# Rescheduling the tail of the differential attention phase: output-projection fills spread over later steps, and the head-norm Ln/Exp work moved into the attention loop

A Trainium2 kernel in raw Bass, reviewed for correctness before it was run.

## The reference

~~~python
import math
import jax, jax.numpy as jnp
from jax import lax
import numpy as np
D_MODEL = 1024
BATCH = 1
SEQ = 512
DEPTH = 1
HEAD_DIM = 64
FOX_HEADS = 8
FOX_WIDTH = FOX_HEADS * HEAD_DIM
DIFF_HEADS = 4
DIFF_QK_DIM = 64
DIFF_V_DIM = 2 * DIFF_QK_DIM
DIFF_WIDTH = DIFF_HEADS * DIFF_V_DIM
MIX_WIDTH = FOX_WIDTH + DIFF_WIDTH
D_FF = ((8 * D_MODEL + 767) // 768) * 256
BLOCK_Q = 128
EPS = 1e-6
NEG_INF = -1e30
SPLIT_SIZES = (
    FOX_WIDTH,
    FOX_WIDTH,
    FOX_WIDTH,
    FOX_HEADS,
    2 * DIFF_HEADS * DIFF_QK_DIM,
    2 * DIFF_HEADS * DIFF_QK_DIM,
    DIFF_WIDTH,
)
IN_WIDTH = sum(SPLIT_SIZES)
def rms_norm(x, g):
    xf = x.astype(jnp.float32)
    y = xf * lax.rsqrt(jnp.mean(xf * xf, axis=-1, keepdims=True) + EPS)
    return (y * g.astype(jnp.float32)).astype(x.dtype)
def alibi_slopes(n):
    return 2.0 ** (-8.0 * jnp.arange(1, n + 1, dtype=jnp.float32) / n)
def fox_attention(q, k, v, log_f):
    b, h, s_len, d = q.shape
    scale = 1.0 / math.sqrt(d)
    c = jnp.cumsum(log_f, axis=-1)
    pos = jnp.arange(s_len)
    def one_block(i):
        t0 = i * BLOCK_Q
        qb = lax.dynamic_slice_in_dim(q, t0, BLOCK_Q, axis=2)
        cb = lax.dynamic_slice_in_dim(c, t0, BLOCK_Q, axis=2)
        tq = t0 + jnp.arange(BLOCK_Q)
        sc = jnp.einsum('bhqd,bhkd->bhqk', qb, k).astype(jnp.float32) * scale
        sc = sc + (cb[..., :, None] - c[..., None, :])
        sc = jnp.where(pos[None, :] <= tq[:, None], sc, NEG_INF)
        p = jax.nn.softmax(sc, axis=-1)
        return jnp.einsum('bhqk,bhkd->bhqd', p.astype(v.dtype), v)
    out = lax.map(one_block, jnp.arange(s_len // BLOCK_Q))
    return jnp.transpose(out, (1, 2, 0, 3, 4)).reshape(b, h, s_len, d)
def diff_attention(q, k, v, lam, slopes):
    b, h, _, s_len, d = q.shape
    dv = v.shape[-1]
    scale = 1.0 / math.sqrt(d)
    pos = jnp.arange(s_len)
    def one_block(i):
        t0 = i * BLOCK_Q
        qb = lax.dynamic_slice_in_dim(q, t0, BLOCK_Q, axis=3)
        tq = t0 + jnp.arange(BLOCK_Q)
        sc = jnp.einsum('bhcqd,bhckd->bhcqk', qb, k).astype(jnp.float32) * scale
        dist = (tq[:, None] - pos[None, :]).astype(jnp.float32)
        sc = sc - slopes[:, None, None, None] * dist
        sc = jnp.where(pos[None, :] <= tq[:, None], sc, NEG_INF)
        p = jax.nn.softmax(sc, axis=-1)
        a = p[:, :, 0] - lam * p[:, :, 1]
        return jnp.einsum('bhqk,bhkd->bhqd', a.astype(v.dtype), v)
    out = lax.map(one_block, jnp.arange(s_len // BLOCK_Q))
    return jnp.transpose(out, (1, 2, 0, 3, 4)).reshape(b, h, s_len, dv)
def first_inputs(seed: int = 0) -> dict:
    key = jax.random.key(seed)
    ks = jax.random.split(key, 16)
    f32 = jnp.float32
    nrm = lambda k, shape, s: jax.random.normal(k, shape, f32) * s
    x = jax.random.normal(ks[0], (BATCH, SEQ, D_MODEL), f32)
    mix_norm_g = 1.0 + nrm(ks[1], (DEPTH, D_MODEL), 0.02)
    w_in = nrm(ks[2], (DEPTH, D_MODEL, IN_WIDTH), D_MODEL ** -0.5)
    b_forget = 3.0 + nrm(ks[3], (DEPTH, FOX_HEADS), 0.5)
    lambda_q1 = nrm(ks[4], (DEPTH, DIFF_QK_DIM), 0.1)
    lambda_k1 = nrm(ks[5], (DEPTH, DIFF_QK_DIM), 0.1)
    lambda_q2 = nrm(ks[6], (DEPTH, DIFF_QK_DIM), 0.1)
    lambda_k2 = nrm(ks[7], (DEPTH, DIFF_QK_DIM), 0.1)
    diff_norm_g = 1.0 + nrm(ks[8], (DEPTH, DIFF_V_DIM), 0.02)
    w_out = nrm(ks[9], (DEPTH, MIX_WIDTH, D_MODEL), MIX_WIDTH ** -0.5)
    ffn_norm_g = 1.0 + nrm(ks[10], (DEPTH, D_MODEL), 0.02)
    w_gate = nrm(ks[11], (DEPTH, D_MODEL, D_FF), D_MODEL ** -0.5)
    w_up = nrm(ks[12], (DEPTH, D_MODEL, D_FF), D_MODEL ** -0.5)
    w_down = nrm(ks[13], (DEPTH, D_FF, D_MODEL), D_FF ** -0.5)
    final_norm_g = 1.0 + nrm(ks[14], (D_MODEL,), 0.02)
    return {"x": x, "mix_norm_g": mix_norm_g, "w_in": w_in, "b_forget": b_forget,
            "lambda_q1": lambda_q1, "lambda_k1": lambda_k1,
            "lambda_q2": lambda_q2, "lambda_k2": lambda_k2,
            "diff_norm_g": diff_norm_g, "w_out": w_out, "ffn_norm_g": ffn_norm_g,
            "w_gate": w_gate, "w_up": w_up, "w_down": w_down,
            "final_norm_g": final_norm_g}
def first_block(x, mix_norm_g, w_in, b_forget, lambda_q1, lambda_k1, lambda_q2,
              lambda_k2, diff_norm_g, w_out, ffn_norm_g, w_gate, w_up, w_down,
              final_norm_g):
    b, s_len, _ = x.shape
    slopes = alibi_slopes(DIFF_HEADS)
    offsets = list(np.cumsum(SPLIT_SIZES)[:-1])
    for l in range(DEPTH):
        h = rms_norm(x, mix_norm_g[l])
        proj = jnp.einsum('bsd,de->bse', h, w_in[l])
        fq, fk, fv, flog, dq, dk, dv = jnp.split(proj, offsets, axis=-1)
        to_heads = lambda t: jnp.transpose(t.reshape(b, s_len, FOX_HEADS, HEAD_DIM), (0, 2, 1, 3))
        log_f = jax.nn.log_sigmoid(flog.astype(jnp.float32) + b_forget[l].astype(jnp.float32))
        log_f = jnp.transpose(log_f, (0, 2, 1))
        fox_out = fox_attention(to_heads(fq), to_heads(fk), to_heads(fv), log_f)
        fox_out = jnp.transpose(fox_out, (0, 2, 1, 3)).reshape(b, s_len, FOX_WIDTH)
        qk_heads = lambda t: jnp.transpose(t.reshape(b, s_len, DIFF_HEADS, 2, DIFF_QK_DIM), (0, 2, 3, 1, 4))
        dv_h = jnp.transpose(dv.reshape(b, s_len, DIFF_HEADS, DIFF_V_DIM), (0, 2, 1, 3))
        lam_init = 0.8 - 0.6 * math.exp(-0.3 * l)
        lam = (jnp.exp(jnp.sum(lambda_q1[l].astype(jnp.float32) * lambda_k1[l].astype(jnp.float32)))
               - jnp.exp(jnp.sum(lambda_q2[l].astype(jnp.float32) * lambda_k2[l].astype(jnp.float32)))
               + lam_init)
        diff_out = diff_attention(qk_heads(dq), qk_heads(dk), dv_h, lam, slopes)
        diff_out = rms_norm(diff_out, diff_norm_g[l]) * (1.0 - lam_init)
        diff_out = jnp.transpose(diff_out, (0, 2, 1, 3)).reshape(b, s_len, DIFF_WIDTH)
        mixed = jnp.concatenate([fox_out, diff_out], axis=-1)
        x = x + jnp.einsum('bse,ed->bsd', mixed, w_out[l])
        h = rms_norm(x, ffn_norm_g[l])
        g = jnp.einsum('bsd,df->bsf', h, w_gate[l])
        u = jnp.einsum('bsd,df->bsf', h, w_up[l])
        x = x + jnp.einsum('bsf,fd->bsd', jax.nn.silu(g) * u, w_down[l])
    return rms_norm(x, final_norm_g)
GRID_W = 64
NA_HEADS = 8
NA_HEAD_DIM = 64
D_ATTN = NA_HEADS * NA_HEAD_DIM
NA_KH = 8
NA_KW = 16
Q_BLOCK_W = 16
K_BLOCK_W = 2 * NA_KW
N_COL_BLOCKS = GRID_W // Q_BLOCK_W
CONV_CH = 512
CONV_K = 31
D_FF_2 = 2816
FFN_CONV_K = 3
D_IN = 3 * D_ATTN + 2 * CONV_CH + 2 * D_MODEL
NEG = -1e30
def _rmsnorm(x, g):
    xf = x.astype(jnp.float32)
    y = xf * lax.rsqrt(jnp.mean(xf * xf, axis=-1, keepdims=True) + EPS)
    return (y * g.astype(jnp.float32)).astype(x.dtype)
def _layernorm(x, g, b):
    xf = x.astype(jnp.float32)
    mu = jnp.mean(xf, axis=-1, keepdims=True)
    var = jnp.mean(jnp.square(xf - mu), axis=-1, keepdims=True)
    y = (xf - mu) * lax.rsqrt(var + EPS)
    return (y * g.astype(jnp.float32) + b.astype(jnp.float32)).astype(x.dtype)
def _dwconv_centred(x, w, b):
    k = w.shape[0]
    pad = k // 2
    y = lax.conv_general_dilated(
        x, w[:, None, :].astype(x.dtype), window_strides=(1,), padding=[(pad, pad)],
        dimension_numbers=("NWC", "WIO", "NWC"), feature_group_count=x.shape[-1])
    return y + b.astype(x.dtype)
def _neighbourhood_attention(q, k, v, rpb):
    bsz, s, h, dh = q.shape
    rows = s // GRID_W
    kh = min(NA_KH, rows)
    scale = NA_HEAD_DIM ** -0.5
    qg = q.reshape(bsz, rows, GRID_W, h, dh)
    kg = k.reshape(bsz, rows, GRID_W, h, dh)
    vg = v.reshape(bsz, rows, GRID_W, h, dh)
    col = jnp.arange(GRID_W)
    col_start = jnp.clip(col - NA_KW // 2, 0, GRID_W - NA_KW)
    blk_start = jnp.minimum(col_start[jnp.arange(N_COL_BLOCKS) * Q_BLOCK_W],
                            GRID_W - K_BLOCK_W)
    key_col = blk_start[:, None] + jnp.arange(K_BLOCK_W)
    q_col = col.reshape(N_COL_BLOCKS, Q_BLOCK_W)
    cs = col_start.reshape(N_COL_BLOCKS, Q_BLOCK_W)
    kc = key_col[:, None, :]
    in_win = (kc >= cs[..., None]) & (kc < cs[..., None] + NA_KW)
    col_off = jnp.clip(kc - q_col[..., None] + NA_KW - 1, 0, 2 * NA_KW - 2)
    rpb_col = rpb.astype(jnp.float32)[:, :, col_off]
    mask = in_win[None, None, :, :, None, :]
    def one_row(r):
        rs = jnp.clip(r - kh // 2, 0, rows - kh)
        q_r = lax.dynamic_index_in_dim(qg, r, axis=1, keepdims=False)
        q_r = q_r.reshape(bsz, N_COL_BLOCKS, Q_BLOCK_W, h, dh)
        k_r = lax.dynamic_slice_in_dim(kg, rs, kh, axis=1)[:, :, key_col]
        v_r = lax.dynamic_slice_in_dim(vg, rs, kh, axis=1)[:, :, key_col]
        row_off = rs + jnp.arange(kh) - r + NA_KH - 1
        bias = jnp.take(rpb_col, row_off, axis=1).transpose(0, 2, 3, 1, 4)
        sc = jnp.einsum("bnqhd,bknjhd->bhnqkj", q_r, k_r).astype(jnp.float32) * scale
        sc = jnp.where(mask, sc + bias[None], NEG)
        p = jax.nn.softmax(sc.reshape(bsz, h, N_COL_BLOCKS, Q_BLOCK_W, kh * K_BLOCK_W), axis=-1)
        p = p.reshape(sc.shape).astype(v.dtype)
        o = jnp.einsum("bhnqkj,bknjhd->bnqhd", p, v_r)
        return o.reshape(bsz, GRID_W, h * dh)
    out = lax.map(one_row, jnp.arange(rows))
    return out.transpose(1, 0, 2, 3).reshape(bsz, s, h * dh)
def second_inputs(seed: int = 0) -> dict:
    key = jax.random.key(seed)
    ks = jax.random.split(key, 20)
    n = jax.random.normal
    f32 = jnp.float32
    L = DEPTH
    return {
        "x": n(ks[0], (BATCH, SEQ, D_MODEL), f32),
        "norm1_g": 1.0 + 0.05 * n(ks[1], (L, D_MODEL), f32),
        "w_in": n(ks[2], (L, D_MODEL, D_IN), f32) * D_MODEL ** -0.5,
        "b_in": 0.01 * n(ks[3], (L, D_IN), f32),
        "rpb": 0.1 * n(ks[4], (L, NA_HEADS, 2 * NA_KH - 1, 2 * NA_KW - 1), f32),
        "w_na_out": n(ks[5], (L, D_ATTN, D_MODEL), f32) * D_ATTN ** -0.5,
        "conv_dw_w": n(ks[6], (L, CONV_K, CONV_CH), f32) * CONV_K ** -0.5,
        "conv_dw_b": 0.01 * n(ks[7], (L, CONV_CH), f32),
        "conv_ln_g": 1.0 + 0.05 * n(ks[8], (L, CONV_CH), f32),
        "conv_ln_b": 0.01 * n(ks[9], (L, CONV_CH), f32),
        "w_conv_out": n(ks[10], (L, CONV_CH, D_MODEL), f32) * CONV_CH ** -0.5,
        "w_out": n(ks[11], (L, D_MODEL, D_MODEL), f32) * D_MODEL ** -0.5,
        "norm2_g": 1.0 + 0.05 * n(ks[12], (L, D_MODEL), f32),
        "w_up": n(ks[13], (L, D_MODEL, 2 * D_FF_2), f32) * D_MODEL ** -0.5,
        "ffn_dw_w": n(ks[14], (L, FFN_CONV_K, 2 * D_FF_2), f32) * FFN_CONV_K ** -0.5,
        "ffn_dw_b": 0.01 * n(ks[15], (L, 2 * D_FF_2), f32),
        "w_down": n(ks[16], (L, D_FF_2, D_MODEL), f32) * D_FF_2 ** -0.5,
        "norm_f_g": 1.0 + 0.05 * n(ks[17], (D_MODEL,), f32),
    }
def second_block(x, norm1_g, w_in, b_in, rpb, w_na_out, conv_dw_w, conv_dw_b, conv_ln_g,
              conv_ln_b, w_conv_out, w_out, norm2_g, w_up, ffn_dw_w, ffn_dw_b, w_down,
              norm_f_g):
    bsz, s, _ = x.shape
    splits = np.cumsum([D_ATTN, D_ATTN, D_ATTN, CONV_CH, CONV_CH, D_MODEL]).tolist()
    for l in range(DEPTH):
        h = _rmsnorm(x, norm1_g[l])
        z = h @ w_in[l] + b_in[l]
        q, k, v, c_a, c_b, g_a, g_b = jnp.split(z, splits, axis=-1)
        qh = q.reshape(bsz, s, NA_HEADS, NA_HEAD_DIM)
        kh = k.reshape(bsz, s, NA_HEADS, NA_HEAD_DIM)
        vh = v.reshape(bsz, s, NA_HEADS, NA_HEAD_DIM)
        br_a = _neighbourhood_attention(qh, kh, vh, rpb[l]) @ w_na_out[l]
        u = c_a * jax.nn.sigmoid(c_b)
        u = _dwconv_centred(u, conv_dw_w[l], conv_dw_b[l])
        u = jax.nn.silu(_layernorm(u, conv_ln_g[l], conv_ln_b[l]))
        br_b = u @ w_conv_out[l]
        merged = jax.nn.sigmoid(g_a) * br_a + jax.nn.sigmoid(g_b) * br_b
        x = x + merged @ w_out[l]
        h2 = _rmsnorm(x, norm2_g[l])
        up = _dwconv_centred(h2 @ w_up[l], ffn_dw_w[l], ffn_dw_b[l])
        gate, val = jnp.split(up, 2, axis=-1)
        x = x + (jax.nn.gelu(gate, approximate=False) * val) @ w_down[l]
    return _rmsnorm(x, norm_f_g)
def setup_inputs(seed=0):
    out = dict(first_inputs(seed))
    for name, value in second_inputs(seed + 1).items():
        if name != "x":
            out[name + "_2"] = value
    return out
def reference(
    x, mix_norm_g, w_in, b_forget, lambda_q1, lambda_k1, lambda_q2, lambda_k2, diff_norm_g,
    w_out, ffn_norm_g, w_gate, w_up, w_down, final_norm_g, norm1_g_2, w_in_2, b_in_2, rpb_2,
    w_na_out_2, conv_dw_w_2, conv_dw_b_2, conv_ln_g_2, conv_ln_b_2, w_conv_out_2, w_out_2,
    norm2_g_2, w_up_2, ffn_dw_w_2, ffn_dw_b_2, w_down_2, norm_f_g_2,
):
    x = first_block(
        x, mix_norm_g, w_in, b_forget, lambda_q1, lambda_k1, lambda_q2, lambda_k2, diff_norm_g,
        w_out, ffn_norm_g, w_gate, w_up, w_down, final_norm_g,
    )
    return second_block(
        x, norm1_g_2, w_in_2, b_in_2, rpb_2, w_na_out_2, conv_dw_w_2, conv_dw_b_2, conv_ln_g_2,
        conv_ln_b_2, w_conv_out_2, w_out_2, norm2_g_2, w_up_2, ffn_dw_w_2, ffn_dw_b_2, w_down_2,
        norm_f_g_2,
    )
_drawn_inputs = setup_inputs
def setup_inputs(seed=0):
    import zlib
    import numpy as np
    out = dict(_drawn_inputs(seed))
    spreads = {}
    factors = {'lambda_k1': 2.77,
     'lambda_q2': 2.911,
     'diff_norm_g': 4.305,
     'ffn_norm_g': 3.79,
     'b_in_2': 7.908,
     'rpb_2': 7.176,
     'conv_dw_b_2': 8.0,
     'conv_ln_g_2': 2.676,
     'conv_ln_b_2': 21.683,
     'ffn_dw_b_2': 7.623}
    for name, (base, spread) in spreads.items():
        noise = np.random.default_rng([zlib.crc32(name.encode()), seed]).standard_normal(out[name].shape)
        drawn = base * np.exp(spread * noise) if base else spread * noise
        out[name] = __import__('jax').numpy.asarray(drawn.astype(out[name].dtype))
    for name, factor in factors.items():
        out[name] = (out[name] * factor).astype(out[name].dtype)
    return out
~~~

## The kernel before

This version passed the check below.

Parts that the change does not touch are left out, as marked.

~~~python
from contextlib import ExitStack
import numpy as np
import concourse.bass as bass
from concourse import mybir
F32 = mybir.dt.float32
F32R = mybir.dt.float32r
BF16 = mybir.dt.bfloat16
I32 = mybir.dt.int32
ALU = mybir.AluOpType
ACT = mybir.ActivationFunctionType
AX = mybir.AxisListType.X
P = 128
S = 512
D = 1024
KD = D // P
TC = S // P
FF = 2816
KF = FF // P
HD = 64
EPS = 1e-6
NEG = -1e30
UNIT = 1024
LAM_INIT = 0.2
GRID = 64
ROWS = S // GRID
RH, CW = 8, 16
RPR, RPC = 2 * RH - 1, 2 * CW - 1
TAPS = 31
WIN = 48
def plan_units():
# ... lines 31 to 33 left out
    FOX_Q, FOX_K, FOX_V, DQ, DK, DV = 0, 512, 1024, 1544, 2056, 2568
# ... lines 35 to 53 left out
    NQ, NK, NV, CA, CB, GA, GB = 0, 512, 1024, 1536, 2048, 2560, 3584
# ... lines 55 to 78 left out
VECS = [("conv_dw_w_2", 4 * TAPS), ("ffn_dw_w_2", 3 * 2 * KF), ("ffn_dw_b_2", 2 * KF), ("b_in_2", 36),
# ... lines 80 to 92 left out
def program(nc, d):
    units, marks = plan_units()
    NU = len(units)
# ... lines 96 to 100 left out
    XH = at("XH", 0, [P, KD, S], F32R)
    XL = at("XL", 16384, [P, KD, S], F32R)
    YF = at("YF", 0, [P, KD, S], F32)
    OUT = at("OUT", 16384, [P, TC, D], F32)
    WH = at("WH", 32768, [P, 4, UNIT], F32R)
    WL = at("WL", 49152, [P, 4, UNIT], F32R)
    RAW = at("RAW", 65536, [P, 2, UNIT], F32)
    X = at("X", 73728, [P, KD, S], F32)
    T = at("T", 90112, [P, 4, 520], F32)
    R = at("R", 98432, [P, S], F32)
    RP = at("RP", 100480, [P, S], F32)
    SS = at("SS", 102528, [P, 2, S], F32)
    SQ = at("SQ", 106624, [P, 2, S], F32)
# ... lines 114 to 120 left out
    PR = at("PR", 117760, [P, 4, S], F32)
    BVB = at("BVB", 102528, [P, S], F32)
    HH = at("HH", 117760, [P, KF, S], F32R)
    HL = at("HL", 117760 + 45056, [P, KF, S], F32R)
    BIG = 125952
    XTM = at("XTM", BIG, [P, TC, D], F32)
    MH = at("MH", BIG, [P, KD, S], F32R)
    ML = at("ML", BIG + 16384, [P, KD, S], F32R)
    def heads_memory(tag, o):
        return dict(VH=at("VH" + tag, o, [P, TC, S], F32R), VL=at("VL" + tag, o + 8192, [P, TC, S], F32R),
                    QH=at("QH" + tag, o + 16384, [P, 2, S], F32R), QL=at("QL" + tag, o + 20480, [P, 2, S], F32R),
                    KH=at("KH" + tag, o + 24576, [P, 2, S], F32R), KL=at("KL" + tag, o + 28672, [P, 2, S], F32R),
                    PTH=at("PTH" + tag, o + 32768, [P, TC, S], F32R), PTL=at("PTL" + tag, o + 40960, [P, TC, S], F32R))
    M1 = heads_memory("1", BIG + 32768)
    ODR = at("ODR", BIG + 8192, [P, 4, S], F32)
    ODN = at("ODN", BIG + 24576, [P, 4, S], F32)
    OF = [RP[:, :], SS[:, 1, :], SQ[:, 1, :], R[:, :]]
    CR = at("CR", BIG + 81920, [P, S], F32R)
    TRI = at("TRI", BIG + 65536, [P, 896], F32R)
    LFH = at("LFH", BIG + 65536 + 3584, [P, TC, P], F32R)
    LFL = at("LFL", BIG + 65536 + 5632, [P, TC, P], F32R)
    CT = at("CT", BIG + 73728, [P, S], F32R)
    STG = at("STG", BIG + 73728 + 2048, [P, 896], F32)
    ROWV = at("ROWV", 117760, [P, 4, P], F32)
    WFR = at("WFR", 119808, [P, KD, 8], F32)
    WFH = at("WFH", 120064, [P, KD, 8], F32R)
    WFL = at("WFL", 120320, [P, KD, 8], F32R)
    Z = at("Z", 120576, [P, 4, TC * 8], F32)
    LAMV = at("LAMV", 121088, [P, 4, HD], F32)
    MKS = at("MKS", 100480, [P, 4, 384], F32)
    FLR = at("FLR", 122112, [P, S], F32)
    KC = at("KC", BIG + 83968, [P, 384], F32)
    NAH = at("NAH", BIG, [P, 4, S], F32R)
    NAL = at("NAL", BIG + 8192, [P, 4, S], F32R)
    BN = at("BN", BIG + 16384, [P, 8, WIN * ROWS], F32)
    BNR = at("BNR", BIG + 70144, [P, ROWS, 8, WIN], F32)
    UW = 544
    UO = 16
    U = at("U", BIG + 28672, [P, 4, UW], F32)
    M2 = heads_memory("2", BIG + 37376)
    SG = at("SG", BIG + 37376, [P, 2 * KD, S], F32)
    LSQ = at("LSQ", BIG + 70144, [P, 2, S], F32)
    LSUM = at("LSUM", BIG + 70144 + 4096, [P, S], F32)
    LR = at("LR", BIG + 70144 + 6144, [P, S], F32)
    CH = at("CH", BIG + 28672, [P, 4, S], F32R)
    CL = at("CL", BIG + 78336, [P, 4, S], F32R)
    MH2 = at("MH2", BIG - 8192, [P, KD, S], F32R)
    ML2 = at("ML2", BIG + 8192, [P, KD, S], F32R)
    IDF = tiny("IDF", [P, P], F32)
    ONE = tiny("ONE", [P, P], F32)
    IDB = tiny("IDB", [P, P], BF16)
    CMB = tiny("CMB", [P, P], BF16)
    NMB = tiny("NMB", [P, 3, 384], BF16)
    VEC = tiny("VEC", [P, n_vec], F32)
    SELF = tiny("SELF", [P, 12], F32)
    SEL = tiny("SEL", [P, 12], F32R)
    BFG = tiny("BFG", [P, 8], F32)
    NM = tiny("NM", [P, 4], F32)
    RS = tiny("RS", [P, 4], F32)
    RI = tiny("RI", [P, 4], F32)
    RT = tiny("RT", [P, TC], F32)
    LAM = tiny("LAM", [P, 8], F32)
    GG = tiny("GG", [P, 8], F32)
    B8 = tiny("B8", [P, 4], F32)
    GD = tiny("GD", [P, 1], F32)
    QC = tiny("QC", [P, 1], F32)
    QI = tiny("QI", [P, 2], I32)
    BT = tiny("BT", [P, 1], F32)
    RPP = at("RPP", BIG + 79872, [P, GRID], F32)
    CST = at("CST", BIG + 79360, [P, P], F32)
    POS = at("POS", BIG + 32768 + 7680, [P, S], F32)
    CZ = [[at("CZ00", 100480, [P, S], F32), at("CZ01", 104576, [P, S], F32)],
          [at("CZ10", 106624, [P, S], F32), at("CZ11", 108672, [P, S], F32)]]
    SHIFT = 56
    scratch = nc.dram_tensor("rpb_shifted", [8, 8 * RPR, SHIFT], F32, kind="Internal").ap()
    Y = [SQ[:, 0, :], SQ[:, 1, :], R[:, :], SS[:, 0, :]]
    RN2 = SS[:, 1, :]
    PS = ctx.enter_context(nc.psum_tensor("PS", [P, 8, S], F32))
    ACC, SCO, TRB, OB = 0, 2, 4, 6
    NB = 2
# ... lines 201 to 203 left out
    def sem(name):
        sems[name] = ctx.enter_context(nc.semaphore(name))
# ... lines 206 to 294 left out
    TL = {}
# ... lines 296 to 302 left out
    UN = {"fox0": 0, "v1": 2, "foxf": 6, "v2": 14, "difff": 18, "out1": 28, "ffn1": marks["ffn1"],
# ... lines 304 to 379 left out
    def _(pool):
# ... lines 381 to 407 left out
        def lo_part(n, s, width=UNIT):
            u = 4 * n + s
            pool.wait_ge(w_hi, u + 1)
            if not (isinstance(n, int) and n == 0):
                pool.wait_ge(w_used, u - 3)
            pool.tensor_tensor(WL[:, s, 0:width], RAW[:, s % 2, 0:width], WH[:, s, 0:width].bitcast(F32),
# ... lines 414 to 429 left out
    NA_KEYS = [(0, 2), (0, 3), (1, 4), (2, 4)]
    def family(kind):
        if kind == "diff":
            sc = [(hd, comp, qb) for hd in range(4) for qb in range(4) for comp in range(2)]
            tr = [(hd, qb) for hd in range(4) for qb in range(4)]
            ready_after = {2 * i + 1: i for i in range(16)}
        else:
            sc = [(hd, hd % 2, qb) for hd in range(8) for qb in range(4)]
            tr = [(hd, qb) for hd in range(8) for qb in range(4)]
            ready_after = {i: i for i in range(32)}
        return sc, tr, ready_after
    FAM = {"fox": dict(mem=M1, fill="foxf", s0=0, t0=0, o0=0),
           "diff": dict(mem=M1, fill="difff", s0=32, t0=32, o0=8),
           "na": dict(mem=M2, fill="naf", s0=64, t0=48, o0=12)}
    N_SCORES = 32
    def fill_plan(kind):
        items = []
        def add(what, idx, a, unit, s0, s1, ends=True, part=0):
            items.append(dict(what=what, idx=idx, a=a, unit=unit, s0=s0, s1=s1, ends=ends, part=part))
        a, u = TL[FAM[kind]["fill"]], UN[FAM[kind]["fill"]]
        qk_steps = [(max(4 * f - 1, 0), 4 * f + 2) for f in range(8)]
        if kind == "fox":
            for f in range(8):
                add("qk", f, a + f, u + f, *qk_steps[f])
            for i in range(3):
                add("v", i, TL["v2"] + i, UN["v2"], N_SCORES + i, N_SCORES + i, False, PT0["v2"] + i + 1)
        elif kind == "na":
            for f in range(6):
                add("qk", f, a + f, u + f, *qk_steps[f])
            for c in range(6):
                s0 = N_SCORES - 8 + 2 * c
                add("gb", c, TL["gates_b"] + c, UN["gates_b"] + c, s0, min(s0 + 1, N_SCORES + 2))
        else:
            order = [("qk", 0, 0, 2), ("qk", 1, 3, 6), ("qk", 2, 7, 9), ("qk", 3, 10, 12), ("oa", 0, 13, 13),
                     ("oa", 1, 14, 14), ("qk", 4, 15, 18), ("qk", 5, 19, 22), ("oa", 2, 23, 24), ("oa", 3, 25, 26),
                     ("oa", 4, 27, 28), ("oa", 5, 29, 31), ("oa", 6, 32, 33), ("oa", 7, 34, 35)]
            for what, idx, s0, s1 in order:
                ends = what == "qk" or idx % 2 == 1
                add(what, idx, a, u, s0, s1, ends, PT0["difff"] + idx // 2 + 1)
                a += 1
                u += ends
        return items
    def fills_done(kind, step):
        return [it for it in fill_plan(kind) if it["s1"] == step]
    def fill_chunks(it, step, n):
        k = it["s1"] - it["s0"] + 1
        i = step - it["s0"]
        return range(n * i // k, n * (i + 1) // k)
    def gate_place(c):
        return KD + 2 * c if c < 4 else KD + 1 + 2 * (c - 4)
    def init_bank(c):
        return (3, 4, 5, 6, 7, 3, 4, 5)[c]
    def early_bank(s):
        return (ACC, ACC + 1, OB, OB + 1)[s]
    def keys_of(kind, qb):
        return NA_KEYS[qb] if kind == "na" else (0, qb + 1)
    def pair_index(kind, hd):
        return hd if kind == "diff" else hd // 2
    def slot_free(kind, i):
        t0 = FAM[kind]["t0"]
        if i < 4:
            return t0
        return t0 + ((i - 4) // 2 + 1 if kind == "diff" else i - 3)
    def parity_of_filler(kind, f):
        return (f // 2 + 1) % 2
    @block.tensor
    def _(pe):
# ... lines 497 to 500 left out
        def need_acc(a):
            if not (isinstance(a, int) and a < 2):
                pe.wait_ge(acc_free, a - 1)
        def fm_chunks(n, s, bank, k0, ks, bh, bl, start, stop, ncols=P, c0=0):
            for k in ks:
                w0 = k * ncols + c0
                ins = mm3(PS[:, ACC + bank, :], WH[:, s, w0:w0 + P], WL[:, s, w0:w0 + P],
                          bh[:, k0 + k, :], bl[:, k0 + k, :], start and k == ks[0], stop and k == ks[-1])
            return ins
        def fm_tile(n, s, a, bh=XH, bl=XL, bank=None):
# ... lines 511 to 593 left out
        def attention(kind):
# ... lines 595 to 629 left out
            def transposes(j):
# ... lines 631 to 636 left out
                i = [k for k, v in ready_after.items() if v == j][0]
                slot = (s0 + i - (1 if kind == "diff" else 0)) % 4
                for k in range(k1 - k0):
                    ins = pe.transpose(PS[:, TRB + g % 2, k * P:(k + 1) * P], PR[:, slot, k * P:(k + 1) * P], IDF[:, :])
                ins.then_inc(tr_ready, 1)
            def pv(hd):
                g = o0 + hd
                pe.wait_ge(ptl_done, t0 + 4 * hd + 4)
                if kind == "diff" and hd >= 2:
                    pe.wait_ge(od_sum, hd - 1)
                elif g >= 2:
                    pe.wait_ge(o_free, g - 1)
                vc = slice(hd * P, hd * P + P) if kind == "diff" else slice((hd // 2) * P, (hd // 2) * P + P)
                for n, kc in enumerate((1, 0, 2, 3) if kind == "na" else range(4)):
                    qs = [qb for qb in range(4) if keys_of(kind, qb)[0] <= kc < keys_of(kind, qb)[1]]
                    if len(qs) == 1:
                        qs = [qs[0] - 1] + qs
                    q = slice(0, S) if n == 0 else slice(qs[0] * P, (qs[-1] + 1) * P)
                    ins = mm3(PS[:, OB + g % 2, q], mem["VH"][:, kc, vc], mem["VL"][:, kc, vc],
                              mem["PTH"][:, kc, q], mem["PTL"][:, kc, q], n == 0, n == 3)
                ins.then_inc(pv_ready, 1)
            def odsum(hd):
                pe.wait_ge(od_sq, hd + 1)
                g = o0 + hd
                pe.matmul(PS[:, OB + g % 2, :], ONE[:, :], SQ[:, 0, :], start=True, stop=True).then_inc(od_ps, 1)
            n = len(sc)
            odq = []
            for i in range(n + 4):
                if i < n:
                    scores(i)
                for hd in odq:
                    odsum(hd)
                odq = []
                if i - 4 in ready_after and ready_after[i - 4] % 4 == 3:
                    hd = ready_after[i - 4] // 4
                    pv(hd)
                    if kind == "diff":
                        odq = [hd]
                for it in fill_plan(kind):
                    if not it["s0"] <= i <= it["s1"]:
                        continue
                    if it["what"] == "v":
                        v_tile("v2", it["idx"])
                        continue
                    u, bank = it["unit"], it["a"] % 2
                    if i == it["s0"]:
                        pe.wait_ge(w_lo, u + 1)
                        need_acc(it["a"])
                    if it["what"] == "oa":
                        ks = fill_chunks(it, i, 4)
                        ins = fm_chunks(u // 4, u % 4, bank, 0, ks, MH, ML, i == it["s0"], i == it["s1"], 256,
                                        P * (it["idx"] % 2))
                    else:
                        ks = fill_chunks(it, i, KD)
                        ins = fm_chunks(u // 4, u % 4, bank, 0, ks, XH, XL, i == it["s0"], i == it["s1"])
                    if i == it["s1"]:
                        ins.then_inc(w_used if it["ends"] else part_ready, 1)
                if i - 2 in ready_after:
                    transposes(ready_after[i - 2])
            for hd in odq:
                odsum(hd)
        attention("fox")
        for i in range(3, 8):
            v_tile("v2", i)
        pe.wait_ge(oh_done, 8)
        pe.wait_ge(o_free, 8)
        attention("diff")
        def mixed_ready(k):
            pe.wait_ge(oh_done, 8 + k + 1)
            pe.wait_ge(o_free, 8 + k + 1)
        def half_units(name, bh, bl, k0=0, hook=None, chunk_ready=None):
            for c in range(0, 8, 2):
                u, a = UN[name] + c // 2, TL[name] + c
                pe.wait_ge(w_lo, u + 1)
                if c == 0:
                    need_acc(a)
# ... lines 713 to 808 left out
    def _(act):
        def hi_part(n, s, width=UNIT):
# ... lines 811 to 814 left out
            act.activation(WH[:, s, 0:width], RAW[:, s % 2, 0:width], ACT.Copy).then_inc(w_hi, 1)
        def hi_next(u):
            if u + 4 < NU:
                hi_part(u // 4 + 1, u % 4, units[u + 4][2] * units[u + 4][4])
        def rstd(dst, k, scale, psum):
            if k == 1:
                act.wait_ge(ss_done, KD)
            else:
                act.wait_ge(norm_ps, k - 1)
            act.activation(dst, psum, ACT.Ln, bias=BT[:, 0:1], scale=scale).then_inc(ln_done, 1)
            act.wait_ge(ln_done, k)
            act.activation(dst, dst, ACT.Exp, scale=-0.5).then_inc(r_ready, 1)
        def tile_t(a, n=S):
            return T[:, a % 4, 4:4 + n]
        def gain_and_square(a, c, gain, sq0, i):
            act.activation(XH[:, c, :], X[:, c, :], ACT.Copy, scale=gain).then_inc(act_done, 1)
            if i >= 2:
                act.wait_ge(ss_done, sq0 + i - 1)
# ... lines 833 to 849 left out
        def v_parts(name, mem, n_pv, hook=None):
            if n_pv:
                act.wait_ge(pv_ready, n_pv)
            for i in range(8):
# ... lines 854 to 859 left out
                if i % 4 == 3:
                    hi_next(UN[name] + 2 * (i // 4))
                    hi_next(UN[name] + 2 * (i // 4) + 1)
        def qk_part(kind, a, par, i, bias=None):
            buf = FAM[kind]["mem"]["QH" if i % 2 == 0 else "KH"]
            act.wait_ge(acc_free, a + 1)
            if bias is None:
                act.activation(buf[:, par, :], tile_t(a), ACT.Copy).then_inc(act_done, 1)
            else:
                act.activation(buf[:, par, :], tile_t(a), ACT.Identity, bias=bias).then_inc(act_done, 1)
        def na_bias(i, pair):
            return B8[:, pair:pair + 1] if i % 2 == 0 else vcol("b_in_2", 4 + pair)
# ... lines 872 to 874 left out
        for i in range(2):
            hi_next(UN["fox0"] + i)
            qk_part("fox", TL["fox0"] + i, 0, i)
        def gate_logs(i):
            if i == 3:
                act.wait_ge(fl_step, 2)
                act.activation(LAM[:, 2:4], LAM[:, 0:2], ACT.Exp).then_inc(fl_act, 1)
                act.wait_ge(fl_step, 8)
                act.activation(Z[:, 2, :], Z[:, 1, :], ACT.Exp, scale=-1.0).then_inc(fl_act, 1)
                act.wait_ge(fl_act, 2)
                act.activation(Z[:, 2, :], Z[:, 2, :], ACT.Ln, bias=1.0).then_inc(fl_act, 1)
            if i == 6:
                act.wait_ge(cum_ps, 1)
                act.wait_ge(cr_dve, 1)
                act.activation(CR[0:8, :], PS[0:8, TRB + 1, :], ACT.Copy).then_inc(cr_act, 1)
                act.activation(CT[32:40, :], PS[32:40, TRB + 1, :], ACT.Copy).then_inc(cr_act, 1)
        v_parts("v1", M1, 0, gate_logs)
        def gate_part(c):
            a = TL["gates_b"] + c
            act.wait_ge(acc_free, a + 1)
            act.activation(SG[:, gate_place(c), :], tile_t(a), ACT.Identity,
                           bias=vcol("b_in_2", 28 + c)).then_inc(act_done, 1)
        def attention(kind):
            f = FAM[kind]
            sc, tr, ready_after = family(kind)
            mem, s0, t0, o0 = f["mem"], f["s0"], f["t0"], f["o0"]
            n = len(sc)
            norm_q = []
            for i in range(n + 5):
                if i < n:
                    hd, half, qb = sc[i]
                    g = s0 + i
                    k0, k1 = keys_of(kind, qb)
                    w = (k1 - k0) * P
                    act.wait_ge(max_ready, g + 1)
                    if slot_free(kind, i):
                        act.wait_ge(tr_ready, slot_free(kind, i))
                    src = PR[:, g % 4, 0:w] if kind == "na" else PS[:, SCO + g % 2, 0:w]
                    act.activation(PR[:, g % 4, 0:w], src, ACT.Exp, scale=-1.0 if kind == "na" else 1.0, bias=NM[:, g % 4:g % 4 + 1],
                                   accum_out=RS[:, g % 4:g % 4 + 1]).then_inc(exp_ready, 1)
                if i - 3 in ready_after:
                    j = ready_after[i - 3]
                    hd, qb = tr[j]
                    g = t0 + j
                    k0, k1 = keys_of(kind, qb)
                    act.wait_ge(tr_ready, g + 1)
                    if o0 + hd > 0:
                        act.wait_ge(pv_ready, o0 + hd)
                    act.activation(mem["PTH"][:, k0:k1, qb * P:(qb + 1) * P],
                                   PS[:, TRB + g % 2, 0:(k1 - k0) * P].rearrange("p (k q) -> p k q", q=P),
                                   ACT.Copy).then_inc(pth_done, 1)
                for it in fills_done(kind, i):
                    fl = it["idx"]
                    if it["what"] == "qk":
                        bias = na_bias(fl, fl // 2 + 1) if kind == "na" else None
                        qk_part(kind, it["a"], parity_of_filler(kind, fl), fl, bias)
                    elif it["what"] == "gb":
                        gate_part(fl)
                    if it["ends"]:
                        hi_next(it["unit"])
                for hd in norm_q:
                    act.wait_ge(od_ps, hd + 1)
                    if hd < 3:
                        act.activation(OF[hd], PS[:, OB + (o0 + hd) % 2, :], ACT.Copy).then_inc(od_sum, 1)
                norm_q = []
                if i - 4 in ready_after and ready_after[i - 4] % 4 == 3:
                    hd = ready_after[i - 4] // 4
                    if kind == "diff":
                        norm_q = [hd]
                    else:
                        act.wait_ge(pv_ready, o0 + hd + 1)
                        r = slice((hd % 2) * HD, (hd % 2) * HD + HD)
                        src = PS[r, OB + (o0 + hd) % 2, :]
                        if kind == "fox":
                            dst = MH[r, hd // 2, :]
                        else:
                            dst, src = grid3(NAH[r, hd // 2, :], "natural"), natural_of(src)
                        act.activation(dst, src, ACT.Copy).then_inc(oh_done, 1)
        attention("fox")
        v_parts("v2", M1, 8)
        attention("diff")
        act.wait_ge(od_ps, 4)
        for hd in range(4):
            act.wait_ge(od_sum, min(hd + 1, 3))
            src = OF[hd] if hd < 3 else PS[:, OB + (8 + hd) % 2, :]
            act.activation(OF[hd], src, ACT.Ln, bias=BT[:, 0:1], scale=1.0 / P).then_inc(od_r, 1)
        for hd in range(4):
            act.wait_ge(od_r, hd + 1)
            act.activation(OF[hd], OF[hd], ACT.Exp, scale=-0.5).then_inc(od_r, 1)
        for hd in range(4):
            act.wait_ge(od_scaled, hd + 1)
            act.activation(MH[:, 4 + hd, :], ODN[:, hd, :], ACT.Copy, scale=GD[:, 0:1]).then_inc(oh_done, 1)
        def residual_tiles(name, gain, sq0, per_tile_units):
            for c in range(KD):
                for u in per_tile_units(c):
                    hi_next(u)
                act.wait_ge(acc_free, TL[name] + c + 1)
                gain_and_square(TL[name] + c, c, vcol(gain, c), sq0, c)
        residual_tiles("out1", "ffn_norm_g", 8, lambda c: [UN["out1"] + c // 2] if c % 2 else [])
        def swiglu_group(i):
            for j in range(2):
                a, b = 2 * j, 2 * j + 1
                t = 4 * i + TL["ffn1"]
                hi_part(i + UN["ffn1"] // 4 + 1, a)
                act.wait_ge(acc_free, t + a + 1)
                act.activation(T[:, a, 4:4 + S], T[:, a, 4:4 + S], ACT.Silu).then_inc(act_done, 1)
                hi_part(i + UN["ffn1"] // 4 + 1, b)
                act.wait_ge(prod, 2 * i + j + 1)
                act.activation(HH[:, bass.ds(2 * i + j, 1), :], T[:, b, 4:4 + S], ACT.Copy).then_inc(act_done, 1)
        def swiglu_last(i):
            for j in range(2):
                a, b = 2 * j, 2 * j + 1
                t = 4 * i + TL["ffn1"]
                hi_next(UN["ffn1"] + 4 * i + a)
                act.wait_ge(acc_free, t + a + 1)
                act.activation(T[:, a, 4:4 + S], T[:, a, 4:4 + S], ACT.Silu).then_inc(act_done, 1)
                hi_next(UN["ffn1"] + 4 * i + b)
                act.wait_ge(prod, 2 * i + j + 1)
                act.activation(HH[:, 2 * i + j, :], T[:, b, 4:4 + S], ACT.Copy).then_inc(act_done, 1)
# ... lines 994 to 997 left out
        for c in range(KD):
            for j in range(3):
                hi_next(UN["down1"] + 3 * c + j)
            a = TL["down1"] + c
            act.wait_ge(acc_free, a + 1)
            if c >= 4:
                act.wait_ge(low_done, L0["down1"] + c - 3)
            act.activation(grid3(tile_t(a), "perm"), perm_of(X[:, c, :]), ACT.Copy,
                           scale=GG[:, c:c + 1]).then_inc(xg_ready, 1)
            act.wait_ge(xg_ready, c + 1)
            act.activation(XH[:, c, :], tile_t(a), ACT.Copy).then_inc(act_done, 1)
            act.wait_ge(ss_done, 16 + 2 * c)
            act.activation(SQ[:, 0, :], X[:, c, :], ACT.Square).then_inc(sq_ready, 1)
            act.activation(SQ[:, 1, :], X[:, c, :], ACT.Square, scale=vcol("final_norm_g", c)).then_inc(sq_ready, 1)
        rstd(R[:, :], 3, 1.0 / D, PS[:, SCO, :])
        act.wait_ge(r_mix, 2)
        act.activation(RP[:, :], SQ[:, 0, :], ACT.Ln, bias=BT[:, 0:1], scale=1.0 / D).then_inc(ln_done, 1)
        act.wait_ge(ln_done, 4)
        act.activation(RP[:, :], RP[:, :], ACT.Exp, scale=-0.5).then_inc(r_ready, 1)
        for i in range(8):
            a = TL["cab"] + i
# ... lines 1019 to 1021 left out
            act.activation(tile_t(a), tile_t(a), func,
                           bias=vcol("b_in_2", (12 if i % 2 == 0 else 16) + i // 2)).then_inc(act_done, 1)
            if i == 3:
                act.wait_ge(bias_in, 16 * 16)
# ... lines 1026 to 1040 left out
        with act.Fori(0, 2) as i:
            for s in range(4):
                hi_part(i + UN["gates_a"] // 4 + 1, s)
                act.wait_ge(acc_free, 4 * i + s + TL["gates_a"] + 1)
                act.activation(SG[:, bass.ds(4 * i + s, 1), :], T[:, s, 4:4 + S], ACT.Sigmoid,
                               bias=VEC[:, bass.ds(4 * i + s + vec_at["b_in_2"] + 20, 1)]).then_inc(act_done, 1)
        for k in range(4):
            act.wait_ge(ln_d, k + 1)
# ... lines 1049 to 1053 left out
        act.wait_ge(ln_ps, 2)
        act.activation(LR[:, :], PS[:, SCO + 1, :], ACT.Ln, bias=BT[:, 0:1], scale=1.0 / S).then_inc(ln_r, 1)
        act.wait_ge(ln_r, 1)
        act.activation(LR[:, :], LR[:, :], ACT.Exp, scale=-0.5).then_inc(ln_r, 1)
        hi_next(UN["na_out"] + 2)
        for k in range(4):
            act.wait_ge(ln_n, k + 1)
            act.activation(Y[k], Y[k], ACT.Silu, scale=vcol("conv_ln_g_2", k),
                           bias=vcol("conv_ln_b_2", k)).then_inc(silu_done, 1)
            act.wait_ge(silu_done, k + 1)
            act.activation(CH[:, k, :], Y[k], ACT.Copy).then_inc(ch_done, 1)
# ... lines 1065 to 1072 left out
        def geglu_group(i, static):
            for j in range(2):
                for v in range(2):
# ... lines 1076 to 1085 left out
                    if not (static and i == 0):
                        act.wait_ge(low_done, 2 * i + j + L0["ffn2"] - 1)
                    act.activation(CZ[j][v][:, :], T[:, s, 4:4 + S], ACT.Identity, scale=wcol, bias=bcol).then_inc(cz_mid, 1)
                act.wait_ge(cz_taps, 4 * i + 2 * j + 1)
                act.activation(CZ[j][0][:, :], CZ[j][0][:, :], ACT.Gelu).then_inc(gelu_done, 1)
# ... lines 1091 to 1106 left out
        for t in range(TC):
            act.wait_ge(out_ps, 2 * t + 2)
            act.activation(OUT[:, t, S:2 * S], PS[:, 4 + (2 * t + 1) % 4, :], ACT.Copy,
                           scale=RT[:, t:t + 1]).then_inc(out_ready[1], 1)
    @block.vector
    def _(dve):
# ... lines 1113 to 1163 left out
        for c in range(KD):
            tile_ready("init", c)
            dve.tensor_copy(X[:, c, :], PS[:, init_bank(c), :]).then_inc(acc_free, 1)
            if c == 1:
                dve.wait_ge(vec_t, 1)
                dve.tensor_copy(VEC[:, :], PS[:, OB + 1, 0:n_vec]).then_inc(vec_ready, 1)
                dve.wait_ge(vec_ready, 1)
            if c:
# ... lines 1172 to 1175 left out
        def rt_copy(k):
            dve.wait_ge(rt_ps, k)
            dve.tensor_copy(RT[:, :], PS[:, SCO + 1, :].rearrange("p (t q) -> p t q", q=P)[:, :, 0]).then_inc(rt_ready, 1)
            dve.wait_ge(rt_ready, k)
        def v_take(name, i, bias=False):
            a, c0, t = TL[name] + i, 256 * (i // 4), i % 4
            tile_ready(name, i)
# ... lines 1183 to 1187 left out
            else:
                dve.tensor_scalar(tile_t(a, 256), ps(a, 256), RT[:, t:t + 1], None, ALU.mult).then_inc(acc_free, 1)
        def v_phase(name, mem, bias, extra=None, taken=0):
            if taken == 0:
                slots_drained(name)
# ... lines 1193 to 1222 left out
        def log_forget(i):
            if i == 1:
# ... lines 1225 to 1229 left out
                dve.scalar_tensor_tensor(out=Z[:, 1, :], in0=Z[:, 0, :], scalar=-1.0, in1=Z[:, 0, :], op0=ALU.mult,
                                         op1=ALU.max).then_inc(fl_step, 1)
                dve.tensor_scalar(Z[:, 3, :], Z[:, 0, :], 0.0, None, ALU.min).then_inc(fl_step, 1)
            if i == 4:
                dve.wait_ge(fl_act, 3)
# ... lines 1235 to 1241 left out
            if i == 5:
# ... lines 1243 to 1245 left out
                dve.tensor_scalar(LAM[:, 5:6], LAM[:, 4:5], LAM_INIT, None, ALU.subtract).then_inc(lam_ready, 1)
                dve.tensor_copy(RI[:, 0:1], BT[:, :]).then_inc(cr_dve, 1)
            if i == 2:
                dve.wait_ge(rpb_in, 16 * RPR)
# ... lines 1250 to 1261 left out
        for i in range(2):
            dve.tensor_tensor_reduce(out=LAMV[:, 2 * i, :], in0=LAMV[:, 2 * i, :], in1=LAMV[:, 2 * i + 1, :], scale=1.0,
                                     scalar=0.0, op0=ALU.mult, op1=ALU.add, accum_out=LAM[:, i:i + 1]).then_inc(fl_step, 1)
        step(dve.tensor_tensor(GG[:, :], vcol("final_norm_g", 0, 8), vcol("norm1_g_2", 0, 8), ALU.mult))
# ... lines 1266 to 1276 left out
        def fill_take(it, kind, r):
            what, i, a = it["what"], it["idx"], it["a"]
            if what == "qk":
                if it["ends"]:
                    dve.wait_ge(w_used, it["unit"] + 1)
                users = [x for x in fill_plan(kind) if x["what"] == "qk" and x["a"] < a and x["a"] % 4 == a % 4]
                if users:
                    dve.wait_ge(low_done, L0[FAM[kind]["fill"]] + users[-1]["idx"] + 1)
# ... lines 1285 to 1291 left out
            else:
                if it["ends"]:
                    dve.wait_ge(w_used, it["unit"] + 1)
                else:
                    dve.wait_ge(part_ready, it["part"])
                dve.tensor_tensor(X[:, i, :], ps(a), X[:, i, :], ALU.add).then_inc(acc_free, 1)
        def gate_take(c):
            a = TL["gates_b"] + c
            dve.wait_ge(w_used, UN["gates_b"] + c + 1)
            if c < 4:
                dve.wait_ge(low_done, L0["gates_b"])
            else:
                dve.wait_ge(act_done, H0["gates_b"] + c - 3)
            dve.tensor_tensor(grid3(tile_t(a), "natural"), natural_of(ps(a)), grid3(RN2, "natural"),
                              ALU.mult).then_inc(acc_free, 1)
        def attention(kind, r, behind=None):
            f = FAM[kind]
            sc, tr, ready_after = family(kind)
            mem, s0, t0, o0, name = f["mem"], f["s0"], f["t0"], f["o0"], f["fill"]
            n = len(sc)
            slots_drained(name)
            for i in range(n + 5):
                if i < n:
                    hd, half, qb = sc[i]
                    g = s0 + i
                    k0, k1 = keys_of(kind, qb)
                    w = (k1 - k0) * P
                    dve.wait_ge(sc_ready, g + 1)
                    src = PS[:, SCO + g % 2, 0:w]
                    if kind == "na":
                        if slot_free(kind, i):
                            dve.wait_ge(tr_ready, slot_free(kind, i))
                        first = 2 * 8 * ROWS if qb == 0 else 0
                        bias = BN[:, hd, first:first + w]
                        dve.wait_ge(exp_ready, g - 3)
                        dve.tensor_tensor_reduce(out=PR[:, g % 4, 0:w], in0=src, in1=bias, scale=1.0,
                                                 scalar=-NEG, op0=ALU.add, op1=ALU.min,
                                                 accum_out=NM[:, g % 4:g % 4 + 1]).then_inc(max_ready, 1)
                    elif g >= 4:
# ... lines 1331 to 1333 left out
                if 1 <= i <= n:
# ... lines 1335 to 1342 left out
                    ri = RI[:, g % 4:g % 4 + 1]
                    if kind == "diff" and half == 1:
                        dve.wait_ge(rinv_done, g + 1)
                        dve.tensor_tensor(ri, ri, LAM[:, 5:6], ALU.mult).then_inc(lam_ready, 1)
# ... lines 1347 to 1351 left out
                    else:
                        dve.wait_ge(rinv_done, g + 1)
                        dve.tensor_scalar(PR[:, g % 4, 0:w], PR[:, g % 4, 0:w], ri, None,
                                          ALU.mult).then_inc(p_half if kind == "diff" else p_ready, 1)
                for it in fills_done(kind, i - 1):
                    if it["what"] == "qk":
                        fl = it["idx"]
                        qk_low(name, fl, parity_of_filler(kind, fl), mem, fl // 2 + 1 if kind == "na" else None, it["a"])
# ... lines 1360 to 1373 left out
                if i - 4 in ready_after and ready_after[i - 4] % 4 == 3:
                    hd = ready_after[i - 4] // 4
                    bank = PS[:, OB + (o0 + hd) % 2, :]
                    if kind == "diff":
                        dve.wait_ge(pv_ready, o0 + hd + 1)
                        dve.tensor_copy(ODR[:, hd, :], bank).then_inc(od_copy, 1)
                        dve.wait_ge(od_copy, hd + 1)
                        if hd:
                            dve.wait_ge(od_ps, hd)
                        dve.tensor_tensor(SQ[:, 0, :], ODR[:, hd, :], ODR[:, hd, :], ALU.mult).then_inc(od_sq, 1)
                    else:
                        dve.wait_ge(oh_done, o0 + hd + 1)
                        rr = slice((hd % 2) * HD, (hd % 2) * HD + HD)
                        if kind == "fox":
# ... lines 1388 to 1416 left out
        for hd in range(4 + 1):
            if hd < 4:
                dve.wait_ge(od_r, 4 + hd + 1)
                dve.tensor_tensor(ODN[:, hd, :], ODR[:, hd, :], OF[hd], ALU.mult).then_inc(od_scaled, 1)
            if hd:
                k = hd - 1
# ... lines 1423 to 1649 left out
_INS = {"x": (S, D), "w_in": None, "b_forget": (8,), "lambda_q1": (HD,), "lambda_k1": (HD,), "lambda_q2": (HD,),
# ... lines 1651 to 1656 left out
def kernel(**inputs):
# ... lines 1658 to 1661 left out
    for name, shape in _INS.items():
# ... lines 1663 to 1665 left out
        d[name] = nc.dram_tensor("in_" + name, a.shape, mybir.dt.from_np(a.dtype), kind="ExternalInput").ap()
    d["out"] = nc.dram_tensor("out_x", (S, D), F32, kind="ExternalOutput").ap()
# ... lines 1668 to 1671 left out
~~~

## The change

The change fills the drain of the differential attention loop with useful work. The output-projection fill tiles `oa2` to `oa7` are spread over steps 24 to 36, so the tensor engine has matmuls while the last head finishes. The last head's sum of squares becomes part of a common final step, `LAST_STEP`. ScalarE takes the Ln of the first three heads at step 32 and the Ln of the fourth plus all the Exps at step 36, and the last weight conversion moves behind the normalised outputs.

~~~diff
--- before.py
+++ after.py
@@ -441,8 +441,9 @@
     FAM = {"fox": dict(mem=M1, fill="foxf", s0=0, t0=0, o0=0),
            "diff": dict(mem=M1, fill="difff", s0=32, t0=32, o0=8),
            "na": dict(mem=M2, fill="naf", s0=64, t0=48, o0=12)}
     N_SCORES = 32
+    LAST_STEP = N_SCORES + 4
     def fill_plan(kind):
         items = []
         def add(what, idx, a, unit, s0, s1, ends=True, part=0):
             items.append(dict(what=what, idx=idx, a=a, unit=unit, s0=s0, s1=s1, ends=ends, part=part))
@@ -460,10 +461,10 @@
                 s0 = N_SCORES - 8 + 2 * c
                 add("gb", c, TL["gates_b"] + c, UN["gates_b"] + c, s0, min(s0 + 1, N_SCORES + 2))
         else:
             order = [("qk", 0, 0, 2), ("qk", 1, 3, 6), ("qk", 2, 7, 9), ("qk", 3, 10, 12), ("oa", 0, 13, 13),
-                     ("oa", 1, 14, 14), ("qk", 4, 15, 18), ("qk", 5, 19, 22), ("oa", 2, 23, 24), ("oa", 3, 25, 26),
-                     ("oa", 4, 27, 28), ("oa", 5, 29, 31), ("oa", 6, 32, 33), ("oa", 7, 34, 35)]
+                     ("oa", 1, 14, 14), ("qk", 4, 15, 18), ("qk", 5, 19, 22), ("oa", 2, 24, 26), ("oa", 3, 27, 29),
+                     ("oa", 4, 30, 32), ("oa", 5, 33, 34), ("oa", 6, 35, 35), ("oa", 7, LAST_STEP, LAST_STEP)]
             for what, idx, s0, s1 in order:
                 ends = what == "qk" or idx % 2 == 1
                 add(what, idx, a, u, s0, s1, ends, PT0["difff"] + idx // 2 + 1)
                 a += 1
@@ -660,9 +661,9 @@
                 g = o0 + hd
                 pe.matmul(PS[:, OB + g % 2, :], ONE[:, :], SQ[:, 0, :], start=True, stop=True).then_inc(od_ps, 1)
             n = len(sc)
             odq = []
-            for i in range(n + 4):
+            for i in range(LAST_STEP + 1):
                 if i < n:
                     scores(i)
                 for hd in odq:
                     odsum(hd)
@@ -692,10 +693,8 @@
                     if i == it["s1"]:
                         ins.then_inc(w_used if it["ends"] else part_ready, 1)
                 if i - 2 in ready_after:
                     transposes(ready_after[i - 2])
-            for hd in odq:
-                odsum(hd)
         attention("fox")
         for i in range(3, 8):
             v_tile("v2", i)
         pe.wait_ge(oh_done, 8)
@@ -899,9 +898,9 @@
             sc, tr, ready_after = family(kind)
             mem, s0, t0, o0 = f["mem"], f["s0"], f["t0"], f["o0"]
             n = len(sc)
             norm_q = []
-            for i in range(n + 5):
+            for i in range(LAST_STEP + 1):
                 if i < n:
                     hd, half, qb = sc[i]
                     g = s0 + i
                     k0, k1 = keys_of(kind, qb)
@@ -922,16 +921,25 @@
                         act.wait_ge(pv_ready, o0 + hd)
                     act.activation(mem["PTH"][:, k0:k1, qb * P:(qb + 1) * P],
                                    PS[:, TRB + g % 2, 0:(k1 - k0) * P].rearrange("p (k q) -> p k q", q=P),
                                    ACT.Copy).then_inc(pth_done, 1)
+                if kind == "diff" and i in (n, LAST_STEP):
+                    for hd in range(3) if i == n else range(3, 4):
+                        act.wait_ge(od_sum, min(hd + 1, 3))
+                        src = OF[hd] if hd < 3 else PS[:, OB + (o0 + hd) % 2, :]
+                        act.activation(OF[hd], src, ACT.Ln, bias=BT[:, 0:1], scale=1.0 / P).then_inc(od_r, 1)
+                if kind == "diff" and i == LAST_STEP:
+                    for hd in range(4):
+                        act.wait_ge(od_r, hd + 1)
+                        act.activation(OF[hd], OF[hd], ACT.Exp, scale=-0.5).then_inc(od_r, 1)
                 for it in fills_done(kind, i):
                     fl = it["idx"]
                     if it["what"] == "qk":
                         bias = na_bias(fl, fl // 2 + 1) if kind == "na" else None
                         qk_part(kind, it["a"], parity_of_filler(kind, fl), fl, bias)
                     elif it["what"] == "gb":
                         gate_part(fl)
-                    if it["ends"]:
+                    if it["ends"] and i < LAST_STEP:
                         hi_next(it["unit"])
                 for hd in norm_q:
                     act.wait_ge(od_ps, hd + 1)
                     if hd < 3:
@@ -952,19 +960,12 @@
                         act.activation(dst, src, ACT.Copy).then_inc(oh_done, 1)
         attention("fox")
         v_parts("v2", M1, 8)
         attention("diff")
-        act.wait_ge(od_ps, 4)
-        for hd in range(4):
-            act.wait_ge(od_sum, min(hd + 1, 3))
-            src = OF[hd] if hd < 3 else PS[:, OB + (8 + hd) % 2, :]
-            act.activation(OF[hd], src, ACT.Ln, bias=BT[:, 0:1], scale=1.0 / P).then_inc(od_r, 1)
-        for hd in range(4):
-            act.wait_ge(od_r, hd + 1)
-            act.activation(OF[hd], OF[hd], ACT.Exp, scale=-0.5).then_inc(od_r, 1)
         for hd in range(4):
             act.wait_ge(od_scaled, hd + 1)
             act.activation(MH[:, 4 + hd, :], ODN[:, hd, :], ACT.Copy, scale=GD[:, 0:1]).then_inc(oh_done, 1)
+        hi_next(fills_done("diff", LAST_STEP)[0]["unit"])
         def residual_tiles(name, gain, sq0, per_tile_units):
             for c in range(KD):
                 for u in per_tile_units(c):
                     hi_next(u)
@@ -1309,9 +1310,9 @@
             sc, tr, ready_after = family(kind)
             mem, s0, t0, o0, name = f["mem"], f["s0"], f["t0"], f["o0"], f["fill"]
             n = len(sc)
             slots_drained(name)
-            for i in range(n + 5):
+            for i in range(LAST_STEP + 1):
                 if i < n:
                     hd, half, qb = sc[i]
                     g = s0 + i
                     k0, k1 = keys_of(kind, qb)
~~~

## The check

The check is the build for the chip, then a run in the instruction-level simulator with its race detector on. The run must end, and the outputs must be finite and agree with the reference within bounds. The ways it can end:

A. it passes
B. a data race: two accesses to the same memory (SBUF, PSUM or DRAM) that nothing orders, a PSUM bank conflict among them
C. a semaphore race: a wait that different increments can meet, or an increment or clear that is not ordered with a wait and can change what the wait sees
D. deadlock or hang: instructions wait on each other for ever, whether the build finds the cycle, the simulator stops, or the run times out
E. NaN or inf turns up in an output or on the way
F. wrong values: finite, but they differ from the reference by more than the check allows
G. a read of memory that was never written or still holds another tile's data, or an access out of bounds
H. the build refuses the kernel: no space, an operand or instruction that the hardware rules do not allow, or a check of the builder such as low-precision accumulation
I. the chip stops the program with an error

## The review, before the run

**Trips and steps.** `LAST_STEP` is 36, so all three loops run i = 0..36. ScalarE and VectorE already ran `n + 5` = 37 trips; TensorE gains one. For diff, `ready_after` maps 2j+1 to j, so `pv(hd)` falls on steps 11, 19, 27, 35 and `odsum(hd)` on 12, 20, 28, 36. `odsum(3)` used to follow the loop and now sits inside step 36, so removing the tail loop loses nothing. For fox and na, step 36 is empty on TensorE: 32 and 34 are not keys and no fill reaches 36.

**The `oa` fills.** `fill_chunks` over four chunks gives 1+1+2 for three steps, 2+2 for two, 4 for one, so `ks` is never empty. ACC banks alternate. `oa4` starts at 30 and needs `oa2` (ends 26). `oa5` at 33 needs `oa3` (29), `oa6` at 35 needs `oa4` (32), and `oa7` at 36 needs `oa5` (34). `part_ready` and `w_used` keep their order. These tiles read `MH` chunks 0..3 only, clear of `ODR`, which overlays chunks 4..7.

**Weights.** The last unit of the phase was requested by `hi_next` of `qk4` at step 18. Moving the final `hi_next` after the `MH` copies keeps unit order. Those copies wait on `od_scaled`, which does not depend on that load, so there is no cycle.

**VectorE's take of `oa7`.** The visible `fills_done(kind, i - 1)` serves `qk_low`. The `fill_take` call is in omitted lines. If it uses step i, it covers 36; if it used i-1, `acc_free` would come up one short and a later phase would hang. This is a smaller doubt.

**`od_r`.** There are three Lns at 32, one at 36, then four Exps: still eight increments, all by ScalarE in order. VectorE's `od_r >= 4 + hd + 1` keeps its meaning.

**`OF` at step 32.** `od_sum` reaches 3 at step 28, so the Lns of heads 0 to 2 read finished SBUF copies. `OF[3]` is `R`, whose fill readers end by step 22.

**Head 3 at step 36: least trust.** Head 3 has no SBUF copy. Its Ln reads `PS[:, OB + (o0 + hd) % 2, :]`, which is OB+1 since o0 + hd = 11. TensorE writes that bank in `pv(3)` at step 35 and `odsum(3)` at step 36, and the latter increments `od_ps` to 4.

The old code had `act.wait_ge(od_ps, 4)` in front of the Lns. The change removes it. The remaining wait is `act.wait_ge(od_ps, hd + 1)` in the `for hd in norm_q` loop, which does run for hd = 3 at step 36. However, the new block stands before `fills_done` and before that loop, so the wait follows both the Ln and the Exps.

The wait inside the new block is `od_sum >= min(4, 3)` = 3, a count ScalarE itself reached at step 28. It says nothing about TensorE.

No indirect order covers it. ScalarE's last dependencies on other engines are the transposed P copy at step 34 and `hi_next` for `oa5`'s unit, which can at most require TensorE's step 34. Step 35 has no ScalarE wait: `oa6` has `ends` false, and the diff branch only sets `norm_q`. `pv(3)` waits on `ptl_done` and `od_sum >= 2`, neither of which follows this Ln.

The Ln is therefore unordered with `pv(3)`'s write, with `odsum(3)`'s write, and with VectorE's `tensor_copy(ODR[:, hd, :], bank)` on the same bank. It could see head 1's old sums, raw PV values or a partial result. The Trainium skill's PSUM page says two engines on one bank and quadrant at once collide, even read against read. The values would also be wrong, or NaN where Ln meets a negative PV value, but the race detector should report the unordered access first.

A 0.03, B 0.88, C 0.01, D 0.03, E 0.02, F 0.02, G 0.005, H 0.003, I 0.002

Forecast: B.

## The result

The version failed with a data race.

~~~text
PsumBankConflict: PSUM bank conflict (core 0): PE WRITE(PS) and the earlier Activation READ(PS) both use PSUM bank 7, partitions 0-31, and nothing orders them: the earlier instruction is Activation instruction #234 and engine PE is only synchronized with Activation instructions through #232. Two engines may not access one 2048-byte PSUM bank within the same 32-partition quadrant at the same time, reads included and whether or not their bytes overlap (here partitions 0-127 on Activation and 0-127 on PE): the bank is one single-ported RAM per partition and the hardware does not arbitrate. On trn2 the NEFF runs to completion and NRT reports TRAINIUM_NC_ERROR_TYPE_PSUM_COLLISION (NRT_EXEC_COMPLETED_WITH_ERR, code 1004), a colliding read can return corrupted data and a colliding Activation or DVE write is mostly dropped; measured for every pairing of a PE write, an Activation read or write and a DVE read or write in one block, clean across quadrants and across banks. Order the two with a semaphore wait, or put them on different banks. (neuron-cc's scheduler fences such pairs, in a pass concourse does not run; Tile serializes the accesses to each PSUM bank.)
Prior Instruction I-7011 : ACT Activation wait:S[od_sum]>=3 out=[dt.float32@R_58_set:[[512, 128], [1, 512]]] in=[dt.float32@PS_set+3584:[[4096, 128], [1, 512]], dt.float32@BT_134_set:[[1, 128], [1, 1]], 0.0078125, 0] func=ActivationFunctionType.Ln  update:S[od_r]++1
Current Instruction I-2692 :  PE Matmult wait:S[od_sum]>=2 out=[dt.float32@PS_set+3584:[[4096, 128], [1, 512]]] in=[dt.float32r@PTH1_75_set:[[2048, 128], [1, 512]], dt.float32r@VH1_69_set+384:[[2048, 128], [1, 128]]] start_tensor_calc=True stop_tensor_calc=False tile_size=(128, 128) tile_position=(0, 0) 
~~~

## The repair

A later version passed the same check. Against the failing version:

~~~diff
--- before.py
+++ after.py
@@ -918,19 +918,22 @@
                     k0, k1 = keys_of(kind, qb)
                     act.wait_ge(tr_ready, g + 1)
                     if o0 + hd > 0:
                         act.wait_ge(pv_ready, o0 + hd)
                     act.activation(mem["PTH"][:, k0:k1, qb * P:(qb + 1) * P],
                                    PS[:, TRB + g % 2, 0:(k1 - k0) * P].rearrange("p (k q) -> p k q", q=P),
                                    ACT.Copy).then_inc(pth_done, 1)
                 if kind == "diff" and i in (n, LAST_STEP):
                     for hd in range(3) if i == n else range(3, 4):
-                        act.wait_ge(od_sum, min(hd + 1, 3))
+                        if hd < 3:
+                            act.wait_ge(od_sum, hd + 1)
+                        else:
+                            act.wait_ge(od_ps, 4)
                         src = OF[hd] if hd < 3 else PS[:, OB + (o0 + hd) % 2, :]
                         act.activation(OF[hd], src, ACT.Ln, bias=BT[:, 0:1], scale=1.0 / P).then_inc(od_r, 1)
                 if kind == "diff" and i == LAST_STEP:
                     for hd in range(4):
                         act.wait_ge(od_r, hd + 1)
                         act.activation(OF[hd], OF[hd], ACT.Exp, scale=-0.5).then_inc(od_r, 1)
                 for it in fills_done(kind, i):
                     fl = it["idx"]
                     if it["what"] == "qk":
~~~

## Why

**The fault.** The change moves head 3's Ln into the attention loop, at `i == LAST_STEP`, and guards it with `act.wait_ge(od_sum, min(hd + 1, 3))`. For hd = 3 that is `od_sum >= 3`. The source is `PS[:, OB + (o0 + hd) % 2, :]`, and 6 + (8 + 3) % 2 = 7, so it reads bank 7.

`od_sum` is incremented by ScalarE itself, in the `norm_q` loop, once for each of heads 0 to 2. Head 2 enters `norm_q` at step 27 and is copied at step 28. The wait at step 36 is therefore already met by ScalarE's own work, and it says nothing about head 3.

Head 3's sum of squares is made later by TensorE. `pv(3)` runs at step 35 (i - 4 = 31, `ready_after[31]` = 15) and writes bank 7. VectorE copies that bank to `ODR`, squares it and increments `od_sq`. `odsum(3)` at step 36 then overwrites bank 7 with the sums and brings `od_ps` to 4.

In the version before, two waits put the Ln behind that. One was the explicit `act.wait_ge(od_ps, 4)` after the loop. The other was `act.wait_ge(od_ps, hd + 1)` in the `norm_q` loop of step 36. The change deletes the first and places the new block in front of the second, so the Ln has neither.

**The message.** The prior instruction is an Ln with `wait:S[od_sum]>=3`. It writes `R`, which is `OF[3]`, and reads `PS_set+3584`; 3584 = 7 × 512, which is bank 7.

The current one is a Matmult with `wait:S[od_sum]>=2`, which is `hd - 1` for hd = 3, and `start_tensor_calc=True`. Its stationary operand is `VH1` + 384. That is key chunk 0 and column 3 × 128, so it is the first matmul of `pv(3)`.

The simulator had taken the Ln before head 3's values had even been written to the bank. The last producer of bank 7 at that point is `odsum(1)` (8 + 1 = 9, odd). In this order head 3 would have been normalised with head 1's sums. `pv(3)` waits only on `ptl_done` and `od_sum >= 2`, neither of which follows the Ln, so nothing holds it back either.

**The repair.** The line that matters is the `else` branch, `act.wait_ge(od_ps, 4)`. In the printed code only `odsum` increments `od_ps`, four times in all, so 4 means `odsum(3)` is complete. That matmul follows `pv(3)` on TensorE. It also waits for `od_sq >= 4`, which VectorE gives only after its copy of the bank. One wait thus orders the Ln after both TensorE writes and after VectorE's read.

It adds no cycle: `pv(3)` and `odsum(3)` do not wait for this Ln. It is a cure, since it restores the data dependence, and does not merely satisfy the checker.

The `if hd < 3` branch is the same wait as before, because `min(hd + 1, 3)` equals `hd + 1` there. The repair leaves the fill schedule, the extra TensorE trip, the moved `odsum` and the moved `hi_next` alone, and the repaired version passes with them.

Placing head 3's Ln, and the Exps that follow it, after the `norm_q` loop of step 36 should also work, since that loop waits for `od_ps >= 4` (not run).

**Not settled.** The run stopped at the first conflict. The final output values and the unordered pairs of the Ln with `odsum(3)` and with VectorE's copy were not reported.

## On a chip

Yes: the Trainium skill's PSUM page says a TensorE write and a ScalarE read in one bank and quadrant at once raise `PSUM_COLLISION`, and that the colliding reader mostly gets wrong data. Even without overlap in time, the code lets the Ln take head 1's old sums for head 3 and raises no error for it. How often either happens on a chip was not run.

## The review in hindsight

The review forecast B and named the pair of engines, the bank and the steps. Two steps decided it. It asked who increments the semaphore in the remaining wait, and found "a count ScalarE itself reached at step 28". It also placed the surviving `od_ps` wait in code order, finding it after both the Ln and the Exps. It then ruled out an indirect order by checking that `pv(3)`'s waits do not follow the Ln and that ScalarE has no wait at step 35.

One point is missing: the explicit `od_ps` wait was redundant in the old code, because the `norm_q` loop of step 36 already gave it. The move in front of that loop, together with the deletion, makes the fault. The remark that Ln of a negative PV value could give NaN was not backed by a run.

The doubt over VectorE's take of `oa7` is closed by the repaired version, which passes without touching that code.

## What to carry to other kernels

When a consumer moves earlier inside a software-pipelined loop, write down each wait it used to stand behind, the implicit ones in the same trip included, and check that every access they ordered it after is still covered by a wait in front of it. For each wait that remains, ask which engine increments the semaphore: a count the waiting engine reached by itself adds no order against a producer on another engine beyond what that engine had already waited for. If one item of a group skips an intermediate copy and reads PSUM directly, it needs to be ordered after the completion of the matmul whose result it reads, which the copy semaphore of its siblings does not show.
